# AdaLN transformer block with attention, pooling branch and product-key expert feed-forward

A Trainium2 kernel in Tile, and a series of changes to it. Each change is traced through the code, then its result is given.

The kernel lists its work as `Step` objects (gates, wide, branch, output, expert down and expert up blocks), and `run()` walks them in the order that `plan()` yields. Weight halves of 1024 columns are queued by `want`, loaded by `fill` into `raw` tiles or lent `spare` slices, handed out first in first out by `take`, and released by `give`. Most steps split weights and activations into high and low float32r parts with ScalarE and VectorE, and TensorE sums three products into PSUM; exact steps multiply the raw fp32 weights. Generators in `side` and `side2` (attention, routing, gate groups, residual) advance between a step's matmul halves and after them, while 64 of the 256 tokens go through a gathered sparse expert path. Tile places every semaphore from the order of the code and gives out slots per tag.

## The inputs

The reference program's inputs, by name, type and shape:

~~~text
x: float32 [1, 256, 2048]
c: float32 [1, 2048]
ada_w: float32 [1, 2048, 12288]
ada_b: float32 [1, 12288]
norm1_g: float32 [1, 2048]
w_in: float32 [1, 2048, 9216]
pool_mix: float32 [1, 4, 128, 128]
pool_scale: float32 [1, 512]
w_attn_branch: float32 [1, 512, 2048]
w_pool_branch: float32 [1, 512, 2048]
w_out: float32 [1, 2048, 2048]
norm2_g: float32 [1, 2048]
peer_wq: float32 [1, 2048, 2048]
peer_keys: float32 [1, 8, 2, 128, 128]
peer_down: float32 [1, 16384, 2048]
peer_up: float32 [1, 16384, 2048]
final_g: float32 [2048]
~~~

## The kernel

This version passes the check below. Parts that the changes do not touch are left out, as marked.

~~~python
from collections import deque
from contextlib import ExitStack
import numpy as np
import concourse.bass as bass
import concourse.tile as tile
from concourse import mybir
from concourse._compat import with_exitstack
F32 = mybir.dt.float32
F32R = mybir.dt.float32r
U32 = mybir.dt.uint32
AF = mybir.ActivationFunctionType
ALU = mybir.AluOpType
AX = mybir.AxisListType
P = 128
D = 2048
S = 256
KC = D // P
EPS = 1e-6
SCALE = 128 ** -0.5
WINDOWS = (2, 4, 8, 16)
NH = 8
TOPK = 16
NB = 128
HB = NB // 2
SP = 64
ND = S - SP
AB = 21
RS = 24
TG = 8
HW = 1024
RAW_BUFS = 5
HL_BUFS = 4
T1_BUFS = 11
S1_BUFS = 4
KS = 9
START_LOADS = 4 * KC + 2 * (KS + KC)
NEG = -1.0e30
CAND_N = [TOPK // (i + 1) for i in range(TOPK)]
CAND_START = [sum(CAND_N[:i]) for i in range(TOPK)]
NCAND = sum(CAND_N)
_CONST = {}
# ... lines 42 to 47 left out
NCONST = _off
COLS = {"ada_b": (0, 96), "norm1_g": (96, 16), "norm2_g": (112, 16), "final_g": (128, 16), "pool_scale": (144, 4)}
NCOLS = 148
# ... lines 51 to 53 left out
    def put(name, a):
        o, w = _CONST[name]
        c[:, o:o + w] = a
# ... lines 57 to 64 left out
    def mask(q0, nk):
        dq = (np.arange(P)[:, None] + q0) - np.arange(nk)[None, :]
        ms = []
        for win, dil in ((128, 1), (512, 4), (2048, 16)):
            ok = (dq >= 0) & (dq % dil == 0) & (dq <= win)
            ms.append(np.where(ok, f(0), f(NEG)))
        return np.concatenate(ms, 1)
# ... lines 72 to 79 left out
def peer_block_kernel(ctx: ExitStack, tc, xT_d, c_d, cols_d, const_d, ada_d, gates_d, wide_d, blk_d, mix_d, br_d,
# ... lines 81 to 83 left out
    def ext(pool):
        return ctx.enter_context(pool)
    per = ext(tc.tile_pool(name="per", bufs=1))
    wst = ext(tc.tile_pool(name="wst", bufs=3))
    big = ext(tc.tile_pool(name="big", bufs=3))
    hdram = ext(tc.tile_pool(name="hdram", bufs=1, space=bass.MemoryType.DRAM))
    psp = ext(tc.tile_pool(name="psp", bufs=8, space=bass.MemoryType.PSUM))
    def b16(shape, dtype, name, one=False):
        if one:
            return big.tile(shape, dtype, tag="one", bufs=1, name=name)
        return big.tile(shape, dtype, tag="b16", name=name)
    def psum(name):
        return psp.tile([P, 512], F32, tag="ps", name=name)
# ... lines 97 to 102 left out
    def fill():
        nonlocal issued
        while loads:
# ... lines 106 to 114 left out
            if raw is None:
                raw = wst.tile([P, HW], F32, tag="raw", bufs=RAW_BUFS, name="raw")
# ... lines 117 to 119 left out
            queue.append((raw, kind))
    def take():
        fill()
        raw, kind = queue.popleft()
        held.append(kind)
        return raw
    def give():
        use[held.popleft()] -= 1
        fill()
    def want(src, w=D):
        for i in range(0, w, HW):
            loads.append(src[:, i:i + HW])
    def split_hi(s, i):
        hw = s.w // 2
        if hw == HW:
            r = take()
        else:
            s.raw = take() if i == 0 else s.raw
            r = s.raw[:, i * hw:(i + 1) * hw]
        hi = wst.tile([P, hw], F32R, tag="hi", bufs=HL_BUFS, name="hi")
        nc.scalar.copy(hi, r)
        s.hs.append(hi)
        return r
    def split_lo(s, i, r):
        lo = wst.tile(list(r.shape), F32R, tag="lo", bufs=HL_BUFS, name="lo")
        nc.vector.tensor_sub(lo, r, s.hs[i].bitcast(F32))
        s.ls.append(lo)
        if s.w == D or i:
            give()
    def split(hi, lo, src):
        nc.scalar.copy(hi, src)
        nc.vector.tensor_sub(lo, src, hi.bitcast(F32))
    def mm3(out, wh, wl, ah, al, start, stop):
        nc.tensor.matmul(out, wh, ah, start=start, stop=False)
        nc.tensor.matmul(out, wh, al, start=False, stop=False)
        nc.tensor.matmul(out, wl, ah, start=False, stop=stop)
    def pair(ps, wh, wl, a, start, stop):
        nc.tensor.matmul(ps[:, :2 * ND], wh, a.rearrange("p s n -> p (s n)"), start=start, stop=False)
        nc.tensor.matmul(ps[:, :ND], wl, a[:, 0, :], start=False, stop=stop)
    def both_halves(ps, out):
        nc.scalar.copy(out, ps[:, ND:2 * ND])
        nc.vector.tensor_add(out, ps[:, :ND], out)
    cols = per.tile([P, -(-NCOLS // 16) * 16], F32, name="cols")[:, :NCOLS]
    ones = per.tile([P, P], F32, name="ones")
    ident = per.tile([P, P], F32, name="ident")
    iota = per.tile([P, P], F32, name="iota")
    mod = per.tile([P, 96], F32, name="mod")
    modp = per.tile([P, 2, 96], F32, name="modp")
    gs1 = per.tile([P, KC], F32, name="gs1")
    gs2 = per.tile([P, KC], F32, name="gs2")
    hT = per.tile([P, KC, S], F32, name="hT")
    x2f = hT.rearrange("p k s -> p (k s)")[:, :KC * ND].rearrange("p (k n) -> p k n", n=ND)
    cb = per.tile([P, D], F32, tag="cb", name="cb")
    def col(name, i=None):
        o, w = COLS[name]
        return cols[:, o:o + w] if i is None else cols[:, o + i:o + i + 1]
    def const(dst, name, eng):
        o, w = _CONST[name]
        eng.dma_start(dst, const_d[:, o:o + w])
    def ada_half(m, i):
        raw = take()
        nc.vector.scalar_tensor_tensor(raw, raw, 1.0, cb[:, i * HW:(i + 1) * HW], op0=ALU.mult, op1=ALU.mult,
                                       accum_out=modp[:, i, m:m + 1])
        give()
    def ada_fix(lo, hi, step=1):
        o = COLS["ada_b"][0]
        m = mod[:, lo:hi:step]
        nc.gpsimd.tensor_add(m, modp[:, 0, lo:hi:step], modp[:, 1, lo:hi:step])
        nc.gpsimd.tensor_add(m, m, cols[:, o + lo:o + hi:step])
    def gscale(dst, g, m0, lo, hi):
        nc.gpsimd.tensor_scalar(dst[:, lo:hi], mod[:, m0 + lo:m0 + hi], 1.0, None, op0=ALU.add)
        nc.gpsimd.tensor_mul(dst[:, lo:hi], dst[:, lo:hi], col(g)[:, lo:hi])
    def rstd_from(dst, tmp, ssum, between=None):
        ms, t = tmp
        nc.vector.tensor_scalar(ms, ssum, 1.0 / D, EPS, op0=ALU.mult, op1=ALU.add)
        nc.scalar.activation(dst, ms, AF.Sqrt)
        if between:
            between()
        nc.vector.reciprocal(dst, dst)
        nc.vector.scalar_tensor_tensor(t, ms, -0.5, dst, op0=ALU.mult, op1=ALU.mult)
        nc.vector.tensor_mul(t, t, dst)
        nc.vector.scalar_tensor_tensor(dst, t, 1.5, dst, op0=ALU.add, op1=ALU.mult)
    class Step:
        def __init__(self, src, mm, evac=None, w=D, ada=(), before=(), after=(), exact=False):
            self.exact = exact
            self.src, self.mm, self.evac, self.w = src, mm, evac, w
            self.ada, self.before, self.after = list(ada), list(before), list(after)
            self.hs, self.ls = [], []
            self.rows, self.ticks = 0, []
    steps = []
    side, side2, score_q = deque(), deque(), []
    late, started = deque(), set()
    def side_step(phase):
        for q in (side, side2):
            while q and (phase == 0 or q[0] in started):
                started.add(q[0])
                if next(q[0], "end") != "end":
                    break
                q.popleft()
                if phase == 1:
                    break
        for g in list(score_q):
            if next(g, "end") == "end":
                score_q.remove(g)
    def plan():
        ready = 0
        for n in range(-1, len(steps)):
            parts = ([], [])
            for part, upto in ((0, 2 * n + 4), (1, 2 * n + 5)):
                while ready < min(upto, 2 * len(steps)):
                    t, half = divmod(ready, 2)
                    if half == 0:
                        for m in steps[t].before:
                            parts[part].extend([("call", m)] if callable(m) else [("ada", m, i) for i in range(2)])
                        parts[part].append(("prep", steps[t]))
                    if not steps[t].exact:
                        parts[part].append(("half", steps[t], half))
                    ready += 1
                if part == 0 and n >= 0:
                    parts[0].extend(("ada",) + m for m in steps[n].ada)
            yield n, parts
    def act(a):
        if a[0] == "ada":
            ada_half(a[1], a[2])
        elif a[0] == "call":
            a[1]()
        elif a[0] == "prep":
            for f in a[1].after:
                f()
        else:
            split_lo(a[1], a[2], a[3] if len(a) > 3 else split_hi(a[1], a[2]))
    def run():
        for n, parts in plan():
            acts = parts[0] + parts[1]
            if n >= 0 and steps[n].exact:
                acts[:0] = [("half", steps[n], i) for i in range(2)]
            for a in acts:
                if a[0] == "ada":
                    want(ada_d[a[1]][:, a[2] * HW:(a[2] + 1) * HW], HW)
                elif a[0] == "half" and (a[2] == 0 or a[1].w == D):
                    w = min(a[1].w, HW)
                    want(a[1].src[:, a[2] * w:a[2] * w + w], w)
        want(fg_d.unsqueeze(0).to_broadcast([P, D]))
        for n, parts in plan():
            s = steps[n] if n >= 0 else None
            if n >= 1:
                first = parts[0][0] if parts[0] else None
                if first and first[0] == "half" and not (s and s.exact):
                    parts[0][0] = first + (split_hi(first[1], first[2]),)
                if steps[n - 1].evac:
                    steps[n - 1].evac()
            if s:
                s.mm(s.hs, s.ls, 0)
                side_step(0)
                s.mm(s.hs, s.ls, 1)
                s.hs, s.ls = None, None
            for a in parts[0]:
                act(a)
            while late:
                late.popleft()()
            for _ in range(s.rows if s else 0):
                sparse_step()
            if s:
                side_step(1)
                for f in s.ticks:
                    f()
            for a in parts[1]:
                act(a)
        if steps[-1].evac:
            steps[-1].evac()
    def block_step(src, act, done, N=S, both=False, **kw):
        st = {}
        def mm(hs, ls, half):
            if half == 0:
                st["ps"] = psum("blk")
            raw = take() if kw.get("exact") else None
            for r in range(8):
                k, c = half * 8 + r, slice(r * P, (r + 1) * P)
                a = act(k)
                if raw is not None:
                    nc.tensor.matmul(st["ps"][:, :ND], raw[:, c], a, start=k == 0, stop=k == KC - 1)
                elif both:
                    pair(st["ps"], hs[half][:, c], ls[half][:, c], a, k == 0, k == KC - 1)
                else:
                    mm3(st["ps"][:, :N], hs[half][:, c], ls[half][:, c], a[:, 0, :], a[:, 1, :], k == 0, k == KC - 1)
            if raw is not None:
                give()
        return Step(src, mm, (lambda: done(st.pop("ps"))) if done else None, **kw)
    pa_ctx = ExitStack()
    pa = pa_ctx.enter_context(tc.tile_pool(name="pa", bufs=2))
    pa1 = pa_ctx.enter_context(tc.tile_pool(name="pa1", bufs=1))
    def tmp1(name):
        return pa.tile([P, S], F32, tag="t1", bufs=T1_BUFS, name=name)
    crow = b16([1, D], F32, "crow", True)
    nc.scalar.dma_start(crow, c_d.unsqueeze(0))
    for q in range(4):
        nc.sync.dma_start(hT[:, 4 * q:4 * q + 4, :], xT_d[:, 4 * q:4 * q + 4, :])
    const(ones, "ones", nc.scalar)
    nc.scalar.dma_start(cols, cols_d)
    warm = b16([P, 512], F32, "warm")
    nc.vector.memset(warm, 0.0)
    tb = pa.tile([P, 4], F32, tag="st", name="tb")
    nc.scalar.activation(tb[:, 0:1], warm[:, 0:1], AF.Silu)
    pw = psum("pw")
    for i in range(3):
        nc.tensor.matmul(pw, warm[:, :P], warm, start=True, stop=True)
    nc.scalar.activation(crow, crow, AF.Silu)
    for q in range(4):
        pc = psum("pc")
        nc.tensor.matmul(pc, ones[0:1, :], crow[:, q * 512:(q + 1) * 512], start=True, stop=True)
        nc.vector.tensor_copy(cb[:, q * 512:(q + 1) * 512], pc)
    sqx = b16([P, 4, 4, S], F32, "sqx")
    for q in range(4):
        nc.scalar.activation(sqx[:, q], hT[:, 4 * q:4 * q + 4, :], AF.Square)
        if q % 2:
            nc.gpsimd.tensor_add(sqx[:, q], sqx[:, q - 1], sqx[:, q])
    nc.scalar.activation(tb[:, 0:1], ones[:, 0:1], AF.Sqrt)
    ssum = psum("ss1")
    for i in range(8):
        nc.tensor.matmul(ssum[:, :S], ones, sqx[:, 2 * (i // 4) + 1, i % 4, :], start=i == 0, stop=i == 7)
    rstd1 = pa.tile([P, S], F32, tag="rs", name="rstd1")
    XA = KC * ND // S
    xns = [per.tile([P, XA, 2, S], F32R, tag="xna", name="xna"), per.tile([P, KC - XA, 2, S], F32R, tag="xnb", name="xnb")]
    def xact(k):
        return xns[k // XA][:, k % XA]
    def norm_chunk(r, gs, m_shift, k, dst, eng, u=None):
        xf = tmp1("xf")
        first = isinstance(dst, list)
        d = dst[k // XA][:, k % XA] if first else dst[:, k]
        n = d.shape[-1]
        x = xf if first else x2f[:, k, :]
        if u is None:
            u = tmp1("u")
            eng.tensor_mul(u, hT[:, k, :], r)
        sc, sh = gs[:, k:k + 1], mod[:, m_shift + k:m_shift + k + 1]
        nc.scalar.activation(d[:, 0, :], u[:, :n], AF.Identity, bias=sh, scale=sc)
        eng.tensor_scalar(x, u[:, :n], sc, sh, op0=ALU.mult, op1=ALU.add)
        if not first:
            eng.tensor_scalar(xf[:, n:], u[:, n:], sc, sh, op0=ALU.mult, op1=ALU.add)
            eng.tensor_copy(xf[:, n - SP:n], xf[:, n:])
        eng.tensor_sub(d[:, 1, :], x, d[:, 0, :].bitcast(F32))
        return xf
    us = {}
    xraw = b16([P, 4, HW], F32, "xraw")
    spare.extend(xraw[:, i, :] for i in range(4))
    acc = []
    def new_acc():
        acc[:] = [psum(f"acc{i}") for i in range(8)]
    def fix(k):
        ada_fix(k, k + 17, 16)
        gscale(gs1, "norm1_g", 16, k, k + 1)
    def scaled(k):
        us[k] = tmp1("u")
        nc.vector.tensor_mul(us[k], hT[:, k, :], rstd1)
    def chunk(k):
        norm_chunk(rstd1, gs1, 0, k, xns, nc.vector, us.pop(k))
    def first():
        fix(0)
        rstd_from(rstd1, (tmp1("ms"), tmp1("rt")), ssum[:, :S])
        scaled(0)
    def gates_step(k):
        st, sp = k in (0, KS), k in (KS - 1, KC - 1)
        def mm(hs, ls, half):
            if half == 0 and st:
                new_acc()
            if half and sp:
                gates_out(k, range(4))
            for r in range(8):
                b = half * 8 + r
                mm3(acc[b // 2][:, (b % 2) * S:(b % 2 + 1) * S], hs[half][:, r * P:(r + 1) * P],
                    ls[half][:, r * P:(r + 1) * P], xact(k)[:, 0, :], xact(k)[:, 1, :],
                    st and b % 2 == 0, sp and b % 2 == 1)
        def prep():
            fix(k + 1)
            chunk(k)
            scaled(k + 1)
        before = [16, 0, first, 17, 1] if k == 0 else [17 + k, 1 + k]
        return Step(gates_d[k], mm, (lambda: gates_out(k, range(4, 8))) if sp else None,
                    before=before if k < KS else [], after=[prep] if k < KS else [])
    def wide_step(k):
        st, sp = k == 0, k == KC - 1
        def mm(hs, ls, half):
            if half == 0 and st:
                new_acc()
            if half and sp:
                values_out(range(4))
            for c in ((0, 1) if half == 0 else (2,)):
                o = (c % 2) * 512
                for t in range(2):
                    mm3(acc[2 * c + t], xact(k)[:, 0, t * P:(t + 1) * P], xact(k)[:, 1, t * P:(t + 1) * P],
                        hs[half][:, o:o + 512], ls[half][:, o:o + 512], st, sp)
            if half:
                for b in range(4):
                    o = 512 + b * P
                    mm3(acc[6 + b // 2][:, (b % 2) * S:(b % 2 + 1) * S], hs[1][:, o:o + P], ls[1][:, o:o + P],
                        xact(k)[:, 0, :], xact(k)[:, 1, :], st and b % 2 == 0, sp and b % 2 == 1)
        return Step(wide_d[k], mm, (lambda: wide_done()) if sp else None)
# ... lines 417 to 432 left out
    cos = pa1.tile([P, S], F32, name="cos")
    sin = pa1.tile([P, S], F32, name="sin")
    mask = pa1.tile([P, 3, S], F32, name="mask")
    mix = pa1.tile([P, 4, P], F32, name="mix")
    def load_rope():
        const(cos, "cos", nc.gpsimd)
        const(sin, "sin", nc.gpsimd)
    def load_consts():
        const(mask.rearrange("p g k -> p (g k)"), "mask", nc.gpsimd)
        const(ident, "ident", nc.gpsimd)
        const(iota, "iota", nc.gpsimd)
        nc.gpsimd.dma_start(mix, mix_d)
    steps[n0 - 4].after.append(load_rope)
    steps[n0 + 1].after.append(load_consts)
    def rope(dst, ps):
        sw, t1 = tmp1("rsw"), tmp1("rt1")
        nc.scalar.copy(sw[0:64, :], ps[64:128, :])
        nc.scalar.copy(sw[64:128, :], ps[0:64, :])
        nc.vector.tensor_mul(t1, ps, cos)
        def rest():
            nc.vector.tensor_mul(sw, sw, sin)
            nc.gpsimd.tensor_add(dst, t1, sw)
        late.append(rest)
# ... lines 456 to 458 left out
    def evacuate(dst, src, i):
        if i % 2:
            nc.vector.tensor_copy(dst, src)
        else:
            nc.scalar.copy(dst, src)
    def gates_out(k, banks):
        if "g" not in big_t:
            big_t["g"] = b16([P, 16, S], F32, "gsp", True)
        for i in banks:
            dst = big_t["g"][:, 2 * i:2 * i + 2, :].rearrange("p b s -> p (b s)")
            if k < KS:
                evacuate(dst, acc[i], i)
            else:
                nc.vector.tensor_add(dst, dst, acc[i])
        if k == KC - 1 and 7 in banks:
            side.append(gates_sigmoid())
    def gates_sigmoid():
        for i in range(4):
            g = big_t["g"][:, 4 * i:4 * i + 4, :]
            nc.scalar.activation(g, g, AF.Sigmoid)
            for b in range(4):
                sgs[divmod(4 * i + b, 2)] = g[:, b, :]
            yield
    def values_out(banks):
        if "v" not in big_t:
            big_t["v"] = b16([P, 2, 1536], F32, "v")
        for i in banks:
            c, t = divmod(i, 2)
            evacuate(big_t["v"][:, t, c * 512:(c + 1) * 512], acc[i], i)
    def qk_of(j):
        if "qk" not in big_t:
            big_t["qk"] = b16([P, 2, 6, S], F32, "qk")
        return big_t["qk"][:, j % 2]
    def wide_done():
        values_out(range(4, 6))
        for b in range(4):
            rope(qk_of(0)[:, b, :], acc[6 + b // 2][:, (b % 2) * S:(b % 2 + 1) * S])
    def get_yp():
        if not yp:
            yp["t"] = b16([P, 2, 4, 2, S], F32R, "yp")
        return yp["t"]
    def attention(j):
        qk, v = qk_of(j), big_t["v"]
        yT = get_yp()[:, 0]
        for c in range(2):
# ... lines 504 to 511 left out
            sm = pa.tile([P, 768], F32, tag="sm", name="sm")
# ... lines 513 to 519 left out
            st = pa.tile([P, 4], F32, tag="st", name="st")
# ... lines 521 to 535 left out
            pt = pa1.tile([P, 768], F32, tag="pt", name="pt")
# ... lines 537 to 580 left out
        def done(ps, g=g):
            p0 = tmp1("p0")
            nc.scalar.copy(p0, ps[:, :S])
            side2.append(pool_side(g, p0))
# ... lines 585 to 588 left out
            def done(ps, j=j, b=b):
                rope(qk_of(j)[:, b, :], ps[:, :S])
                if b == 5:
                    late.append(lambda: side.append(attention(j)))
# ... lines 593 to 595 left out
    def gate_steps(c):
        nonlocal nb
        out = []
        for b in range(2):
            def done(ps, b=b):
                sg = tmp1("sg")
                nc.scalar.activation(sg, ps[:, :S], AF.Sigmoid)
                sgs[c, b] = sg
            out.append(block_step(blk_d[nb], xact, done))
            nb += 1
        return out
    def branch_step(c):
        st = {}
        def mm(hs, ls, half):
            if half == 0:
                st["ps"] = psum("br")
            act = yp["t"][:, half]
            for r in range(4):
                mm3(st["ps"][:, half * S:(half + 1) * S], hs[half][:, r * P:(r + 1) * P],
                    ls[half][:, r * P:(r + 1) * P], act[:, r, 0, :], act[:, r, 1, :], r == 0, r == 3)
# ... lines 616 to 646 left out
    def table(func):
        t = pp["st"] if "st" in pp else pa.tile([P, 4], F32, tag="st", name="tb")
        nc.scalar.activation(t[:, 0:1], ones[:, 0:1], func)
    hsp = hdram.tile([P, KC, S], F32, name="hsp")
    sqs = pa.tile([P, S], F32, tag="rs", name="sqs")
    aT = []
    AN = S + 2
# ... lines 654 to 660 left out
        def rest():
            nc.vector.scalar_tensor_tensor(a[:, r, 1, :S], hT[:, c, :], g, a[:, r, 0, :S].bitcast(F32),
                                           op0=ALU.mult, op1=ALU.subtract)
# ... lines 664 to 675 left out
    for c in range(KC):
        steps.append(block_step(wout_d[c], lambda k: mgd[k // 8][:, k % 8],
                                lambda ps, c=c: wo_done(c, ps)))
    order = list(range(32, 48)) + list(range(64, 80)) + list(range(48, 64))
    order = [(m, i) for m in order for i in range(2)]
    todo = deque(order)
    span = steps[n0:w0 + 13]
    total, seen = sum(t.w for t in span), 0
    for t in span:
        seen += t.w
        while len(order) - len(todo) < seen * len(order) // total:
            t.ada.append(todo.popleft())
    steps[w0 + 2].ticks.append(lambda: table(AF.Sqrt))
    def fix_mods():
        ada_fix(32, 48)
        ada_fix(64, 80)
        gscale(gs2, "norm2_g", 64, 0, KC)
    assert all(m[0] in range(48, 64) for s in steps[w0 - 1:] for m in s.ada)
    steps[w0].after.append(fix_mods)
    def fix_shift():
        ada_fix(48, 64)
        for q in range(2):
            a = aT[q]
            s8 = mod[:, 48 + 8 * q:56 + 8 * q].unsqueeze(2).to_broadcast([P, 8, 2])
            nc.scalar.copy(a[:, :, 0, S:AN], s8)
            nc.vector.tensor_sub(a[:, :, 1, S:AN], s8, a[:, :, 0, S:AN].bitcast(F32))
    x2 = {}
    TV, TI = [], []
    def norm2_stats(sq_last):
# ... lines 705 to 708 left out
        rstd2 = x2["r"] = pa.tile([P, S], F32, tag="rs", name="rstd2")
        rstd_from(rstd2, (tmp1("ms"), tmp1("rt")), ps[:, :S])
        x2["t"] = per.tile([P, KC, 2, ND], F32R, tag="xna", name="xn2")
        x2["rows"] = per.tile([P, D], F32, tag="xnb", name="rows2")
        xfs = []
        def rows(k):
            if k % 4 == 0:
                x2["xt"] = psum("xt")
            nc.tensor.transpose(x2["xt"][:, k % 4 * P:(k % 4 + 1) * P], xfs[k][:, ND - SP:], ident)
            if k % 4 == 3:
                nc.scalar.copy(x2["rows"][:, (k - 3) * P:(k + 1) * P], x2["xt"])
# ... lines 720 to 743 left out
    def scores(hp, ps):
# ... lines 745 to 750 left out
        qT, sh = tmp1("qT"), pa.tile([P, 2], F32, tag="qsh", name="qsh")
# ... lines 752 to 775 left out
    def route():
        pk, pk2, pg = pp["pk"], pp["pk2"], pp["pg"]
        def s1(name):
            return pk2.tile([P, TOPK, TOPK], F32, tag="s1", bufs=S1_BUFS, name=name)
        stt = pk.tile([P, 2, TOPK], F32, name="stt")
        const(stt[:, 0, :], "start", nc.gpsimd)
        const(stt[:, 1, :], "dstart", nc.gpsimd)
        pp["rt"] = RT = [pk.tile([P, ND], F32, name=f"rt{i}") for i in range(3)]
        for t in range(2):
            yield
            tv = TV[t].rearrange("p (h s) k -> p h s k", s=2)
            cand = pg.tile([P, NH, NCAND], F32, tag="gst", name="cand")
# ... lines 788 to 795 left out
            four = pg.tile([P, 4, NH, TOPK], F32, tag="o1", bufs=4, name="four")
            cv, gt, pos, d1 = (four[:, i] for i in range(4))
            e = pg.tile([P, 3, NH, TOPK], F32, tag="o2", bufs=4, name="e12")
            ti = pg.tile([P, NH, 2, TOPK], F32, tag="o2", bufs=4, name="tif")
            cp = pg.tile([P, NH, TOPK], U32, tag="o1", bufs=4, name="cp")
            for h in range(0, NH, 4):
                tmp = s1("tmpc").rearrange("p a b -> p (a b)")
                top16([(cv[:, h + i, :], cp[:, h + i, :], cand[:, h + i, :], tmp[:, i * 64:i * 64 + NCAND])
                       for i in range(4)])
                if h == 0:
                    yield
                    yield
            gz = pk.tile([P, NH, 4], F32, tag="gz", name="gz")
            nc.vector.tensor_tensor(gt, cv, cv[:, :, 0:1].to_broadcast([P, NH, TOPK]), op=ALU.subtract)
            nc.scalar.activation(gt, gt, AF.Exp)
            nc.vector.tensor_copy(pos, cp)
# ... lines 812 to 815 left out
            yield
            nc.vector.reduce_sum(gz[:, :, 0:1], gt, axis=AX.X)
            nc.vector.reciprocal(gz[:, :, 1:2], gz[:, :, 0:1])
            nc.vector.tensor_mul(gz[:, :, 2:3], gz[:, :, 0:1], gz[:, :, 1:2])
            nc.vector.tensor_scalar(gz[:, :, 2:3], gz[:, :, 2:3], -1.0, 2.0, op0=ALU.mult, op1=ALU.add)
            nc.vector.tensor_mul(gz[:, :, 1:2], gz[:, :, 1:2], gz[:, :, 2:3])
            nc.vector.tensor_tensor(gt, gt, gz[:, :, 1:2].to_broadcast([P, NH, TOPK]), op=ALU.mult)
            def row(a):
                return a.unsqueeze(1).to_broadcast([P, TOPK, TOPK])
            def each(a):
                return a.unsqueeze(2).to_broadcast([P, TOPK, TOPK])
# ... lines 827 to 861 left out
    NG = ND // TG
    half_state = [dict(A=[], evac=0, g=0), dict(A=[], evac=0, g=NG)]
    gdram = ext(tc.tile_pool(name="gdram", bufs=1, space=bass.MemoryType.DRAM))
    g2d = gdram.tile([P, NG, HB, TG], F32, name="g2d")
    NA = -(-HB // AB)
    def get_A(hs, q):
        while len(hs["A"]) <= q:
            n = min(AB, HB - AB * len(hs["A"]))
            if n == AB:
                hs["A"].append(b16([P, NG, n, TG], F32, "A"))
            else:
                tail = hT.rearrange("p k s -> p (k s)")[:, KC * ND:KC * ND + NG * n * TG]
                hs["A"].append(tail.rearrange("p (g n u) -> p g n u", n=n, u=TG))
        return hs["A"][q]
    def load_gates(n, q, parts=4):
        def load(g):
            a = get_A(half_state[1], q)
            nc.sync.dma_start(a[:, g], g2d[:, g, q * AB:q * AB + a.shape[2], :])
        for i in range(parts):
            g = slice(i * NG // parts, (i + 1) * NG // parts)
            steps[n + i].ticks.append(lambda g=g: load(g))
    def gate_groups():
        hs = half_state[0]
        pk2 = pp["pg"]
        i1, i2, gt = pp["rt"]
        HG = TG // 2
        def onehots(g):
            out = []
            for b in range(2):
                t0 = g * TG + b * HG
                o1 = pk2.tile([P, HG, P], F32, tag="o1", bufs=4, name="o1")
                o2 = pk2.tile([P, HG, P], F32, tag="o2", bufs=4, name="o2")
                nc.vector.tensor_tensor(o2, iota.unsqueeze(1).to_broadcast([P, HG, P]),
                                        i2[:, t0:t0 + HG].unsqueeze(2).to_broadcast([P, HG, P]), op=ALU.is_equal)
                for u in range(HG):
                    nc.vector.tensor_scalar(o1[:, u, :], iota, i1[:, t0 + u:t0 + u + 1], gt[:, t0 + u:t0 + u + 1],
                                            op0=ALU.is_equal, op1=ALU.mult)
                out.append((o1, o2))
            return out
        yield
        ohs = [onehots(0)]
        yield
        yield
        ohs.append(onehots(1))
        yield
        for g in range(NG):
            gps = []
            for o1, o2 in ohs.pop(0):
                gp = psum("gps")
                for u in range(HG):
                    nc.tensor.matmul(gp[:, u * P:(u + 1) * P], o2[:, u, :], o1[:, u, :], start=True, stop=True)
                gps.append(gp.rearrange("p (u i) -> p i u", i=P))
            yield
            n = hs["evac"]
            gst = pk2.tile([P, HB, TG], F32, tag="gst", name="gst")
            for b, gv in enumerate(gps):
                us = slice(b * HG, (b + 1) * HG)
                for q in range(NA):
                    lo, hi = q * AB, min(q * AB + AB, HB)
                    mid = min(max(n, lo), hi)
                    dst = get_A(hs, q)[:, g, :, us]
                    if mid > lo:
                        nc.vector.tensor_mul(dst[:, :mid - lo, :], gv[:, lo:mid, :], dst[:, :mid - lo, :])
                    if hi > mid:
                        nc.scalar.copy(dst[:, mid - lo:, :], gv[:, mid:hi, :])
                nc.scalar.copy(gst[:, :, us], gv[:, HB:, :])
            nc.scalar.dma_start(g2d[:, g], gst)
            hs["g"] = g + 1
            yield
            if g + 2 < NG:
                ohs.append(onehots(g + 2))
            yield
    def h_done(half, bl, ps):
        hs = half_state[half]
        dst = get_A(hs, bl // AB)[:, :, bl % AB, :]
        n = hs["g"]
        if n:
            hsum = pp["pk2"].tile([P, NG, TG], F32, tag="s1", bufs=S1_BUFS, name="hsum")
            src = hsum
            if half:
                both_halves(ps, hsum.rearrange("p g u -> p (g u)"))
            else:
                src = ps[:, :ND].rearrange("p (g u) -> p g u", u=TG)
            nc.scalar.activation(hsum, src, AF.Gelu)
            if n < NG:
                nc.scalar.copy(dst[:, n:], hsum[:, n:])
            late.append(lambda: nc.vector.tensor_mul(dst[:, :n], hsum[:, :n], dst[:, :n]))
        else:
            nc.scalar.activation(dst, ps[:, :ND].rearrange("p (g u) -> p g u", u=TG), AF.Gelu)
        hs["evac"] = bl + 1
    def room(where=None):
        spare.clear()
        if where == "h":
            f = hT.rearrange("p k s -> p (k s)")
            spare.extend(f[:, i * HW:(i + 1) * HW] for i in range(KC * ND // HW))
        elif where:
            spare.extend(wst.tile([P, HW], F32, tag="hi", bufs=HL_BUFS, name="spare") for _ in range(HL_BUFS))
    def open_late():
        pa_ctx.close()
        pp["pk"] = ext(tc.tile_pool(name="pk", bufs=1))
        pp["pk2"] = ext(tc.tile_pool(name="pk2", bufs=2))
        pp["ctx"] = ExitStack()
        pp["pg"] = pp["ctx"].enter_context(tc.tile_pool(name="pg", bufs=2))
        side.append(route())
    def x2act(k):
        return x2["t"][:, k]
    def up_step(half, bl, oc):
        hs = half_state[half]
        st = {}
        def prep():
            assert hs["g"] == NG
            src = hs["A"][bl // AB][:, :, bl % AB, :]
            a = pp["pk2"].tile([P, 2 * ND], F32R, tag="a2", bufs=3, name="a2")
            nc.scalar.copy(a[:, :ND].rearrange("p (g u) -> p g u", u=TG), src)
            for n0, n, o in ((0, P, P + 2 * SP), (P, SP, ND)):
                nc.vector.tensor_sub(a[:, o:o + n].rearrange("p (g u) -> p g u", u=TG), src[:, n0 // TG:(n0 + n) // TG],
                                     a[:, n0:n0 + n].rearrange("p (g u) -> p g u", u=TG).bitcast(F32))
            st["a"] = a
        def mm(h_, l_, part):
            if bl == 0 and part == 0:
                oc.extend(psum(f"oc{i}") for i in range(8))
            a, last = st["a"], half == 1 and bl == HB - 1
            if last and part == 0:
                return
            def go(q, t, low):
                o, c = oc[2 * q + t], slice((q % 2) * 512, (q % 2 + 1) * 512)
                w = (l_ if low else h_)[q // 2][:, c]
                st_, sp_ = bl == 0 and not low, low and bl == HB - 1
                if t:
                    nc.tensor.matmul(o, a[:, P:P + 2 * SP], w, start=st_, stop=sp_)
                else:
                    nc.tensor.matmul(o, a[:, :P], w, start=st_, stop=sp_)
                    if not low:
                        nc.tensor.matmul(o, a[:, P + 2 * SP:], w, start=False, stop=False)
            if last:
                order = [(q, t, low) for t in (1, 0) for q in range(4) for low in (False, True)]
            else:
                order = [(q, t, low) for low in (False, True) for q in (2 * part, 2 * part + 1) for t in range(2)]
            for o in order:
                go(*o)
        return Step(up_d[half * HB + bl], mm, after=[prep])
    sp = {}
    NP = P // 2
    table_rows = {"down": rows_d, "up": up_d.rearrange("b p d -> (b p) d")}
    def sparse_picks(i1, i2, scratch, gt):
        pk = pp["pk"]
        sp["idx"] = pk.tile([P, NP], U32, name="spidx")
        sp["g"] = pk.tile([P, NP], F32, name="spg")
        sp["h"] = pk.tile([P, NP], F32, name="sph")
        nc.vector.scalar_tensor_tensor(scratch, i1, float(P), i2, op0=ALU.mult, op1=ALU.add)
        for dst, a in ((sp["h"], scratch), (sp["g"], gt)):
            nc.scalar.copy(dst[:SP], a[SP:, :NP])
            nc.scalar.copy(dst[SP:], a[SP:, NP:])
        nc.vector.tensor_copy(sp["idx"], sp["h"])
        gather(0)
        gather(1)
    def gather(j):
        rows = b16([P, 2, D], F32, "rows", True) if "rows" not in sp else sp["rows"]
        sp["rows"] = rows
        nc.gpsimd.indirect_dma_start(rows[:, j % 2, :], None, table_rows["down" if j < NP else "up"],
                                     bass.IndirectOffsetOnAxis(sp["idx"][:, j % NP:j % NP + 1], 0))
    def sparse_step():
        j = sp.get("j", 0)
        if j == 2 * NP:
            return
        sp["j"] = j + 1
        r = sp["rows"][:, j % 2, :]
        a, h = x2["rows"], sp["h"]
        if j < NP:
            nc.vector.scalar_tensor_tensor(r, r, 1.0, a, op0=ALU.mult, op1=ALU.mult, accum_out=h[:, j:j + 1])
            if j == NP - 1:
                nc.scalar.activation(h, h, AF.Gelu)
                nc.vector.tensor_mul(h, h, sp["g"])
        elif j == NP:
            nc.vector.tensor_scalar_mul(a, r, h[:, 0:1])
        else:
            nc.vector.scalar_tensor_tensor(a, r, h[:, j - NP:j - NP + 1], a, op0=ALU.mult, op1=ALU.add)
        if j + 2 < 2 * NP:
            gather(j + 2)
        elif j == 2 * NP - 1:
            fin["rows"] = r = sp["rows"][:, 0, :]
            nc.scalar.copy(r[SP:], a[:SP])
            for q in range(4):
                c = slice(q * 512, (q + 1) * 512)
                late.append(lambda c=c: nc.vector.tensor_add(r[SP:, c], r[SP:, c], a[SP:, c]))
    fin = {}
    def fold(dst, ps):
        nc.scalar.copy(dst, ps[SP:])
        nc.vector.tensor_add(dst, ps[:SP], dst)
    def keep(oc):
        pp["ctx"].close()
        pp["pf"] = ext(tc.tile_pool(name="pf", bufs=1))
        fin["acc"] = pp["pf"].tile([P, 2, D], F32, name="acc")
        for q in range(4):
            c = slice(q * 512, (q + 1) * 512)
            evacuate(fin["acc"][:, 0, c], oc[2 * q], q)
            fold(fin["acc"][:SP, 1, c], oc[2 * q + 1])
    def gate_row():
        ada_fix(80, 96)
        row = gdram.tile([KC, P], F32, name="g2row")
        nc.gpsimd.dma_start(row.rearrange("k p -> p k"), mod[:, 80:96])
        fin["g2b"] = per.tile([P, D], F32, tag="cb", name="g2b")
        nc.gpsimd.dma_start(fin["g2b"], row.rearrange("k p -> (k p)").unsqueeze(0).to_broadcast([P, D]))
    def residual():
        g2b = fin["g2b"]
        yield
        for t in range(2):
            for q in range(4):
                acc = fin["acc"][:, t, q * 512:(q + 1) * 512]
                pt = psum("hpt")
                for i in range(4):
                    nc.tensor.transpose(pt[:, i * P:(i + 1) * P], hT[:, 4 * q + i, t * P:(t + 1) * P], ident)
                yield
                n = SP if t else P
                nc.vector.tensor_mul(acc[:n], acc[:n], g2b[:n, q * 512:(q + 1) * 512])
                nc.vector.tensor_add(acc[:n], acc[:n], pt[:n])
                if t:
                    nc.scalar.copy(acc[SP:], pt[SP:])
                yield
    for half in range(2):
        n0 = len(steps)
        for bl in range(HB):
            steps.append(block_step(down_d[half * HB + bl], x2act if half else lambda k: x2f[:, k, :],
                                    lambda ps, half=half, bl=bl: h_done(half, bl, ps), both=half == 1, exact=half == 0))
        if half == 0:
            for m in range(2 * KC):
                steps[n0 - 12 + m].ada.append((80 + m // 2, m % 2))
            steps[n0 + 1].ticks.append(lambda: room("split"))
            steps[n0 + 2].ticks.append(open_late)
            steps[n0 + 5].ticks.append(lambda: side.append(gate_groups()))
            steps[n0 + 22].ticks.append(gate_row)
            steps[n0 + HB - 8].ticks.append(lambda: room())
        oc = []
        for bl in range(HB):
            steps.append(up_step(half, bl, oc))
        if half == 0:
            steps[-1].evac = lambda oc=oc: keep(oc)
    for q in range(NA - 2):
        load_gates(n0 - HB + AB * (q + 1) + 1, q)
    load_gates(n0 + 18, NA - 2)
    load_gates(n0 + 24, NA - 1, 1)
    share = [0.95] * (HB - RS) + [0.47] * HB + [0.42] * HB + [0.55] * (HB - 4)
    total, seen = sum(share), 0.0
    for i, w in enumerate(share):
        n = int(seen / total * 2 * NP + 1e-6)
        seen += w
        steps[n0 - 2 * HB + RS + i].rows = int(seen / total * 2 * NP + 1e-6) - n
    steps[n0 - HB + 1].ticks.append(lambda: room("h"))
    steps[n0 - 8].ticks.append(lambda: room())
    steps[n0 + 26].ticks.append(lambda: room("h"))
    for q in range(4):
        steps[n0 + 2 + 2 * q].ticks.append(lambda c=slice(4 * q, 4 * q + 4): nc.sync.dma_start(hT[:, c, :], hsp[:, c, :]))
    steps[n0 + 10].ticks.append(lambda: side.append(residual()))
    run()
    pk, pk2 = pp["pk"], pp["pk2"]
    small = pk.tile([P, 2, 8], F32, name="small")
    acc, g2b = fin["acc"], fin["g2b"]
    fgb = [take() for _ in range(D // HW)]
    nc.scalar.activation(small[:, 0, 7:8], ones[:, 0:1], AF.Sqrt)
    for t in (1, 0):
        for q in range(4):
            c = slice(q * 512, (q + 1) * 512)
            tmp = b16([P, 512], F32, "fin")
            src = oc[2 * q + t]
            if t:
# ... lines 1127 to 1134 left out
        for q in range(4):
            c = slice(q * 512, (q + 1) * 512)
            nc.vector.scalar_tensor_tensor(acc[:, t, c], acc[:, t, c], sm[:, 5:6], fgb[q // 2][:, (q % 2) * 512:(q % 2 + 1) * 512], op0=ALU.mult, op1=ALU.mult)
            (nc.sync if q % 2 else nc.scalar).dma_start(out_d[t, :, c], acc[:, t, c])
def _blocks(w, cols):
    return np.ascontiguousarray(np.stack(
        [w[:, c:c + P].reshape(KC, P, P).transpose(1, 0, 2).reshape(P, D) for c in cols]))
def prepare(inputs):
# ... lines 1143 to 1145 left out
    AW = 1536
    def colpack(t):
        return t.reshape(-1, P).T
# ... lines 1149 to 1161 left out
    C = np.ascontiguousarray
# ... lines 1163 to 1181 left out
def finish(o):
    return np.ascontiguousarray(o.reshape(1, S, D))
def kernel(**inputs):
# ... lines 1185 to 1188 left out
    for name, arr in prepare(inputs).items():
        arrays[f"in_{name}_dram"] = arr
        args.append(nc.dram_tensor(f"in_{name}_dram", arr.shape, mybir.dt.from_np(arr.dtype),
                                   kind="ExternalInput").ap())
    out = nc.dram_tensor("out_0_dram", (2, P, D), F32, kind="ExternalOutput").ap()
# ... lines 1194 to 1198 left out
~~~

## The check

Each version is built for the chip and then run in the instruction-level simulator with its race detector on. The run must end, and the outputs must be finite and agree with the reference within bounds. A version can fail by a data race (a PSUM bank conflict among them), a semaphore race, a deadlock, NaN or inf, wrong values, a read of memory that it has not written, or a refusal by the build. The simulator fills memory that was never written with NaN and refuses most reads of bytes that still belong to an earlier tile. Tile gives a tile its slot at its first write; tiles of one tag take their slots in the order in which the code first writes them, while other ready work may be reordered; a deadlock over slots is found when the kernel is built.

## Change 1, to the kernel above

~~~diff
--- before.py
+++ after.py
@@ -685,7 +685,7 @@
         seen += t.w
         while len(order) - len(todo) < seen * len(order) // total:
             t.ada.append(todo.popleft())
-    steps[w0 + 2].ticks.append(lambda: table(AF.Sqrt))
+    steps[w0 + 2].tick = lambda: table(AF.Sqrt)
     def fix_mods():
         ada_fix(32, 48)
         ada_fix(64, 80)
@@ -805,7 +805,7 @@
                 if h == 0:
                     yield
                     yield
-            gz = pk.tile([P, NH, 4], F32, tag="gz", name="gz")
+            gz = pk.tile([P, NH, 3], F32, tag="gz", name="gz")
             nc.vector.tensor_tensor(gt, cv, cv[:, :, 0:1].to_broadcast([P, NH, TOPK]), op=ALU.subtract)
             nc.scalar.activation(gt, gt, AF.Exp)
             nc.vector.tensor_copy(pos, cp)
~~~

The change assigns the table(AF.Sqrt) lambda to a tick attribute of steps[w0 + 2] instead of appending it to ticks, and narrows the gz tile from four columns to three. Two things are to be checked: whether every result is independent of that table(AF.Sqrt) call, which run() reaches only through s.ticks, and whether every access to gz stays within columns 0 to 2.

`run()` calls what a step carries with `for f in s.ticks:`. `Step` is an ordinary class, so `steps[w0 + 2].tick = lambda: table(AF.Sqrt)` only adds an attribute which that loop does not visit. `table` activates `ones[:, 0:1]` into column 0 of a scratch tile `t` and returns nothing. `rstd_from` issues its own `nc.scalar.activation(dst, ms, AF.Sqrt)`. The ScalarE page of the Trainium skill states that the back end puts a table load before every activation that needs one. Losing the call moves a table load and changes no value.

`gz` is now `[P, NH, 3]`. `reduce_sum` writes `gz[:, :, 0:1]`, `reciprocal` writes `1:2` from it, and `tensor_mul` writes `2:3` from both. The `tensor_scalar` rewrites `2:3`, the next `tensor_mul` rewrites `1:2`, and `gt` is scaled by `1:2`. The highest slice printed ends at 3, and each column is written before it is read. A row of three fp32 values keeps every start a multiple of 4 bytes. The fourth column carried nothing here.

Verdict: it passes the check.

Result: the version passed the check.

## Change 2, to the kernel above

~~~diff
--- before.py
+++ after.py
@@ -252,7 +252,8 @@
         for n, parts in plan():
             acts = parts[0] + parts[1]
             if n >= 0 and steps[n].exact:
-                acts[:0] = [("half", steps[n], i) for i in range(2)]
+                pre = int(n >= 1 and parts[0] != [] and parts[0][0][0] == "half")
+                acts[pre:pre] = [("half", steps[n], i) for i in range(2)]
             for a in acts:
                 if a[0] == "ada":
                     want(ada_d[a[1]][:, a[2] * HW:(a[2] + 1) * HW], HW)
@@ -264,7 +265,7 @@
             s = steps[n] if n >= 0 else None
             if n >= 1:
                 first = parts[0][0] if parts[0] else None
-                if first and first[0] == "half" and not (s and s.exact):
+                if first and first[0] == "half":
                     parts[0][0] = first + (split_hi(first[1], first[2]),)
                 if steps[n - 1].evac:
                     steps[n - 1].evac()
~~~

The change lets run() issue the leading split_hi ahead of the previous evac on exact steps too, and moves that half's load ahead of the exact step's own loads. Two things are to be checked: whether the want() order in acts equals the order of take() calls, and whether give() keeps held and use consistent while split_hi's raw is still unread by split_lo.

`plan()` puts half 1 of step n+1 at the head of `parts[0]`, and only if that step is not exact. The exact steps are the 64 down blocks of half 0, followed by `up_step`, so the new branch fires once, at block 63. There `pre` is 1, and the loads are queued as up half 1, the two halves of block 63, then the rest. `run()` takes in that order: `split_hi` before `evac`, one `take()` in each half of `mm`, then the remaining acts. Both sides test n >= 1 and a leading "half", so they agree.

`held` goes 1 after the early take, 2 and 1 in each half of `mm`, then 0 at `split_lo`'s `give()`. The gives in `mm` pop the early entry's kind first. `room()` emptied `spare` at block 56, and blocks 57 to 62 take twelve halves, more than the nine buffers (5 `raw`, 4 lent) in flight, so every kind held is the same. A load issued meanwhile gets a new `raw` tile, and Tile frees the early one only after `split_lo` reads it.

Verdict: it passes the check.

Result: the version passed the check.

## Change 3, to the kernel above

This one passes the check and is taken as given; a later change starts from it.

~~~diff
--- before.py
+++ after.py
@@ -230,7 +230,8 @@
                     t, half = divmod(ready, 2)
                     if half == 0:
                         for m in steps[t].before:
-                            parts[part].extend([("call", m)] if callable(m) else [("ada", m, i) for i in range(2)])
+                            parts[part].extend([("call", m)] if callable(m) else [("ada",) + m] if isinstance(m, tuple)
+                                               else [("ada", m, i) for i in range(2)])
                         parts[part].append(("prep", steps[t]))
                     if not steps[t].exact:
                         parts[part].append(("half", steps[t], half))
@@ -359,9 +360,10 @@
             eng.tensor_copy(xf[:, n - SP:n], xf[:, n:])
         eng.tensor_sub(d[:, 1, :], x, d[:, 0, :].bitcast(F32))
         return xf
-    us = {}
-    xraw = b16([P, 4, HW], F32, "xraw")
-    spare.extend(xraw[:, i, :] for i in range(4))
+    us, xfs1 = {}, {}
+    for n in ("xraw", "xraw2"):
+        xraw = b16([P, 4, HW], F32, n)
+        spare.extend(xraw[:, i, :] for i in range(4))
     acc = []
     def new_acc():
         acc[:] = [psum(f"acc{i}") for i in range(8)]
@@ -372,7 +374,7 @@
         us[k] = tmp1("u")
         nc.vector.tensor_mul(us[k], hT[:, k, :], rstd1)
     def chunk(k):
-        norm_chunk(rstd1, gs1, 0, k, xns, nc.vector, us.pop(k))
+        xfs1[k] = norm_chunk(rstd1, gs1, 0, k, xns, nc.vector, us.pop(k))
     def first():
         fix(0)
         rstd_from(rstd1, (tmp1("ms"), tmp1("rt")), ssum[:, :S])
@@ -384,18 +386,30 @@
                 new_acc()
             if half and sp:
                 gates_out(k, range(4))
+            raw = take() if k < KS else None
             for r in range(8):
-                b = half * 8 + r
-                mm3(acc[b // 2][:, (b % 2) * S:(b % 2 + 1) * S], hs[half][:, r * P:(r + 1) * P],
-                    ls[half][:, r * P:(r + 1) * P], xact(k)[:, 0, :], xact(k)[:, 1, :],
-                    st and b % 2 == 0, sp and b % 2 == 1)
+                b, c = half * 8 + r, slice(r * P, (r + 1) * P)
+                o = acc[b // 2][:, (b % 2) * S:(b % 2 + 1) * S]
+                start, stop = st and b % 2 == 0, sp and b % 2 == 1
+                if raw is not None:
+                    nc.tensor.matmul(o, raw[:, c], xfs1[k], start=start, stop=stop)
+                else:
+                    mm3(o, hs[half][:, c], ls[half][:, c], xact(k)[:, 0, :], xact(k)[:, 1, :], start, stop)
+            if raw is not None:
+                give()
         def prep():
-            fix(k + 1)
+            if k == 1:
+                fix(1)
+            if k:
+                fix(k + 1)
             chunk(k)
             scaled(k + 1)
-        before = [16, 0, first, 17, 1] if k == 0 else [17 + k, 1 + k]
+        if k == 0:
+            before = [(16, 0), (0, 0), (16, 1), (0, 1), 17, first]
+        else:
+            before = ([1] if k == 1 else []) + [17 + k, 1 + k]
         return Step(gates_d[k], mm, (lambda: gates_out(k, range(4, 8))) if sp else None,
-                    before=before if k < KS else [], after=[prep] if k < KS else [])
+                    before=before if k < KS else [], after=[prep] if k < KS else [], exact=k < KS)
     def wide_step(k):
         st, sp = k == 0, k == KC - 1
         def mm(hs, ls, half):
~~~

## Change 4, on top of change 1

~~~diff
--- before.py
+++ after.py
@@ -159,7 +159,7 @@
     def both_halves(ps, out):
         nc.scalar.copy(out, ps[:, ND:2 * ND])
         nc.vector.tensor_add(out, ps[:, :ND], out)
-    cols = per.tile([P, -(-NCOLS // 16) * 16], F32, name="cols")[:, :NCOLS]
+    cols = per.tile([P, NCOLS], F32, name="cols")
     ones = per.tile([P, P], F32, name="ones")
     ident = per.tile([P, P], F32, name="ident")
     iota = per.tile([P, P], F32, name="iota")
@@ -200,12 +200,12 @@
         nc.vector.tensor_mul(t, t, dst)
         nc.vector.scalar_tensor_tensor(dst, t, 1.5, dst, op0=ALU.add, op1=ALU.mult)
     class Step:
-        def __init__(self, src, mm, evac=None, w=D, ada=(), before=(), after=(), exact=False):
+        def __init__(self, src, mm, evac=None, w=D, ada=(), before=(), after=(), tick=None, exact=False):
             self.exact = exact
             self.src, self.mm, self.evac, self.w = src, mm, evac, w
-            self.ada, self.before, self.after = list(ada), list(before), list(after)
+            self.ada, self.before, self.after, self.tick = list(ada), list(before), list(after), tick
             self.hs, self.ls = [], []
-            self.rows, self.ticks = 0, []
+            self.rows = 0
     steps = []
     side, side2, score_q = deque(), deque(), []
     late, started = deque(), set()
@@ -281,8 +281,8 @@
                 sparse_step()
             if s:
                 side_step(1)
-                for f in s.ticks:
-                    f()
+                if s.tick:
+                    s.tick()
             for a in parts[1]:
                 act(a)
         if steps[-1].evac:
@@ -873,13 +873,9 @@
                 tail = hT.rearrange("p k s -> p (k s)")[:, KC * ND:KC * ND + NG * n * TG]
                 hs["A"].append(tail.rearrange("p (g n u) -> p g n u", n=n, u=TG))
         return hs["A"][q]
-    def load_gates(n, q, parts=4):
-        def load(g):
-            a = get_A(half_state[1], q)
-            nc.sync.dma_start(a[:, g], g2d[:, g, q * AB:q * AB + a.shape[2], :])
-        for i in range(parts):
-            g = slice(i * NG // parts, (i + 1) * NG // parts)
-            steps[n + i].ticks.append(lambda g=g: load(g))
+    def load_gates(q):
+        a = get_A(half_state[1], q)
+        nc.sync.dma_start(a, g2d[:, :, q * AB:q * AB + a.shape[2], :])
     def gate_groups():
         hs = half_state[0]
         pk2 = pp["pg"]
@@ -949,13 +945,6 @@
         else:
             nc.scalar.activation(dst, ps[:, :ND].rearrange("p (g u) -> p g u", u=TG), AF.Gelu)
         hs["evac"] = bl + 1
-    def room(where=None):
-        spare.clear()
-        if where == "h":
-            f = hT.rearrange("p k s -> p (k s)")
-            spare.extend(f[:, i * HW:(i + 1) * HW] for i in range(KC * ND // HW))
-        elif where:
-            spare.extend(wst.tile([P, HW], F32, tag="hi", bufs=HL_BUFS, name="spare") for _ in range(HL_BUFS))
     def open_late():
         pa_ctx.close()
         pp["pk"] = ext(tc.tile_pool(name="pk", bufs=1))
@@ -1056,15 +1045,14 @@
             c = slice(q * 512, (q + 1) * 512)
             evacuate(fin["acc"][:, 0, c], oc[2 * q], q)
             fold(fin["acc"][:SP, 1, c], oc[2 * q + 1])
-    def gate_row():
+    def residual():
         ada_fix(80, 96)
         row = gdram.tile([KC, P], F32, name="g2row")
         nc.gpsimd.dma_start(row.rearrange("k p -> p k"), mod[:, 80:96])
-        fin["g2b"] = per.tile([P, D], F32, tag="cb", name="g2b")
-        nc.gpsimd.dma_start(fin["g2b"], row.rearrange("k p -> (k p)").unsqueeze(0).to_broadcast([P, D]))
-    def residual():
-        g2b = fin["g2b"]
-        yield
+        g2b = fin["g2b"] = per.tile([P, D], F32, tag="cb", name="g2b")
+        nc.gpsimd.dma_start(g2b, row.rearrange("k p -> (k p)").unsqueeze(0).to_broadcast([P, D]))
+        for _ in range(4):
+            yield
         for t in range(2):
             for q in range(4):
                 acc = fin["acc"][:, t, q * 512:(q + 1) * 512]
@@ -1084,34 +1072,33 @@
             steps.append(block_step(down_d[half * HB + bl], x2act if half else lambda k: x2f[:, k, :],
                                     lambda ps, half=half, bl=bl: h_done(half, bl, ps), both=half == 1, exact=half == 0))
         if half == 0:
-            for m in range(2 * KC):
-                steps[n0 - 12 + m].ada.append((80 + m // 2, m % 2))
-            steps[n0 + 1].ticks.append(lambda: room("split"))
-            steps[n0 + 2].ticks.append(open_late)
-            steps[n0 + 5].ticks.append(lambda: side.append(gate_groups()))
-            steps[n0 + 22].ticks.append(gate_row)
-            steps[n0 + HB - 8].ticks.append(lambda: room())
+            steps[n0 + 2].tick = open_late
+            steps[n0 + 5].tick = lambda: side.append(gate_groups())
         oc = []
         for bl in range(HB):
             steps.append(up_step(half, bl, oc))
+            if half == 0 and bl % AB == 1 and bl > AB:
+                steps[-1].tick = lambda q=bl // AB - 1: load_gates(q)
         if half == 0:
             steps[-1].evac = lambda oc=oc: keep(oc)
-    for q in range(NA - 2):
-        load_gates(n0 - HB + AB * (q + 1) + 1, q)
-    load_gates(n0 + 18, NA - 2)
-    load_gates(n0 + 24, NA - 1, 1)
+    steps[n0].tick = lambda: load_gates(NA - 2)
+    steps[n0 + 24].tick = lambda: load_gates(NA - 1)
     share = [0.95] * (HB - RS) + [0.47] * HB + [0.42] * HB + [0.55] * (HB - 4)
     total, seen = sum(share), 0.0
     for i, w in enumerate(share):
         n = int(seen / total * 2 * NP + 1e-6)
         seen += w
         steps[n0 - 2 * HB + RS + i].rows = int(seen / total * 2 * NP + 1e-6) - n
-    steps[n0 - HB + 1].ticks.append(lambda: room("h"))
-    steps[n0 - 8].ticks.append(lambda: room())
-    steps[n0 + 26].ticks.append(lambda: room("h"))
-    for q in range(4):
-        steps[n0 + 2 + 2 * q].ticks.append(lambda c=slice(4 * q, 4 * q + 4): nc.sync.dma_start(hT[:, c, :], hsp[:, c, :]))
-    steps[n0 + 10].ticks.append(lambda: side.append(residual()))
+    def room(on):
+        spare.clear()
+        if on:
+            f = hT.rearrange("p k s -> p (k s)")
+            spare.extend(f[:, i * HW:(i + 1) * HW] for i in range(KC * ND // HW))
+    steps[n0 - HB + 1].tick = lambda: room(True)
+    steps[n0 - 8].tick = lambda: room(False)
+    steps[n0 + 26].tick = lambda: room(True)
+    steps[n0 + 1].tick = lambda: nc.sync.dma_start(hT, hsp)
+    steps[n0 + 4].tick = lambda: side.append(residual())
     run()
     pk, pk2 = pp["pk"], pp["pk2"]
     small = pk.tile([P, 2, 8], F32, name="small")
~~~

The change replaces the ticks list with a single tick per step, loads gates and hT in whole transfers, folds gate_row into residual, and removes the ada appends for 80 to 95. Two things are to be checked: whether residual finishes reading hT before load_gates(NA - 1) and room(True) reuse it, and whether modp columns 80 to 95 are written before ada_fix(80, 96) reads them.

`steps[n0 + 4].tick` appends `residual()` to `side`, and each step calls `side_step(0)` and `side_step(1)`, one `next` each. The generator yields 4 times and then twice for each of 8 (t, q) pairs, 20 in all, so calls 1 to 21 run from n0 + 5 to n0 + 15. The last transposes of `hT` are in call 19, at n0 + 14. `load_gates(NA - 1)` is at n0 + 24 and `room(True)` at n0 + 26, so their writes follow in the code and Tile holds them behind the reads.

`modp` is filled one column half at a time by `accum_out=modp[:, i, m:m + 1]` in `ada_half`. The start phase serves columns 0 to 31, and `order` lists 32 to 47, 64 to 79 and 48 to 63. Columns 80 to 95 came from `steps[n0 - 12 + m].ada.append((80 + m // 2, m % 2))`, 32 halves, which the diff deletes.

The first `next` on `residual` runs `ada_fix(80, 96)`. Its first `tensor_add` reads `modp[:, 0, 80:96]` and `modp[:, 1, 80:96]`, which hold nothing. The residual gate would be built from values that no `ada_half` computed.

Verdict: it reads memory that it has not written, or goes out of bounds.

Result: the version read memory that it had not written, or went out of bounds.

~~~text
RuntimeError: Attempt to read data for sbuf tensor modp_76 (id: 11) accessed memory that's uninitialized
~~~

## Change 5, on top of change 3

~~~diff
--- before.py
+++ after.py
@@ -325,15 +325,20 @@
     for i in range(3):
         nc.tensor.matmul(pw, warm[:, :P], warm, start=True, stop=True)
     nc.scalar.activation(crow, crow, AF.Silu)
+    pcs = []
     for q in range(4):
         pc = psum("pc")
         nc.tensor.matmul(pc, ones[0:1, :], crow[:, q * 512:(q + 1) * 512], start=True, stop=True)
-        nc.vector.tensor_copy(cb[:, q * 512:(q + 1) * 512], pc)
+        pcs.append(pc)
+        if q < 2:
+            nc.vector.tensor_copy(cb[:, q * 512:(q + 1) * 512], pc)
     sqx = b16([P, 4, 4, S], F32, "sqx")
     for q in range(4):
         nc.scalar.activation(sqx[:, q], hT[:, 4 * q:4 * q + 4, :], AF.Square)
         if q % 2:
             nc.gpsimd.tensor_add(sqx[:, q], sqx[:, q - 1], sqx[:, q])
+    for q in (2, 3):
+        nc.scalar.copy(cb[:, q * 512:(q + 1) * 512], pcs[q])
     nc.scalar.activation(tb[:, 0:1], ones[:, 0:1], AF.Sqrt)
     ssum = psum("ss1")
     for i in range(8):
~~~

The change keeps all four pc tiles in a list, copies the first two to cb on nc.vector as before, and copies the last two on nc.scalar after the Square activations. Two things are to be checked: whether the psp slots suffice with four pc tiles live beside pw and ssum, and whether cb's upper half is written before ada_half reads it.

`psp` has `bufs=8` for the one tag `"ps"`, and each tile is one 2 KiB bank. Before `run()` the code first writes `pw`, four `pc` tiles and `ss1`, six tiles for eight slots. `pc` 2 and 3 now live until the two `nc.scalar.copy` calls, which stand after the `Square` activations. Those activations need the `hT` loads and the `sqx` slot, and neither waits on a PSUM tile. The eight `acc` tiles of `new_acc()` are first written in the first gates step, and they wait for copies and reads that need nothing from `acc`. The chain runs one way, so no slot wait closes.

`ada_half` reads `cb[:, i * HW:(i + 1) * HW]`. Half 0 is columns 0 to 1023, from q = 0 and 1 on VectorE; half 1 is 1024 to 2047, from q = 2 and 3 on ScalarE. All four copies are written before `run()`, which issues every `ada_half`, so Tile makes the i = 1 readers wait for ScalarE's copies. ScalarE may read PSUM, as the Trainium skill's PSUM page states, and the copy is fp32 to fp32.

Verdict: it passes the check.

Result: the version passed the check.

## Change 6, on top of change 1

~~~diff
--- before.py
+++ after.py
@@ -159,7 +159,7 @@
     def both_halves(ps, out):
         nc.scalar.copy(out, ps[:, ND:2 * ND])
         nc.vector.tensor_add(out, ps[:, :ND], out)
-    cols = per.tile([P, -(-NCOLS // 16) * 16], F32, name="cols")[:, :NCOLS]
+    cols = per.tile([P, NCOLS], F32, name="cols")
     ones = per.tile([P, P], F32, name="ones")
     ident = per.tile([P, P], F32, name="ident")
     iota = per.tile([P, P], F32, name="iota")
@@ -685,7 +685,7 @@
         seen += t.w
         while len(order) - len(todo) < seen * len(order) // total:
             t.ada.append(todo.popleft())
-    steps[w0 + 2].tick = lambda: table(AF.Sqrt)
+    steps[w0 + 2].ticks.append(lambda: table(AF.Sqrt))
     def fix_mods():
         ada_fix(32, 48)
         ada_fix(64, 80)
@@ -990,13 +990,13 @@
                 if t:
                     nc.tensor.matmul(o, a[:, P:P + 2 * SP], w, start=st_, stop=sp_)
                 else:
-                    nc.tensor.matmul(o, a[:, :P], w, start=st_, stop=sp_)
-                    if not low:
-                        nc.tensor.matmul(o, a[:, P + 2 * SP:], w, start=False, stop=False)
+                    nc.tensor.matmul(o, a[:, :P], w, start=st_, stop=False)
+                    if low:
+                        nc.tensor.matmul(o, a[:, P + 2 * SP:], h_[q // 2][:, c], start=False, stop=sp_)
             if last:
                 order = [(q, t, low) for t in (1, 0) for q in range(4) for low in (False, True)]
             else:
-                order = [(q, t, low) for low in (False, True) for q in (2 * part, 2 * part + 1) for t in range(2)]
+                order = [(q, t, low) for q in (2 * part, 2 * part + 1) for t in range(2) for low in (False, True)]
             for o in order:
                 go(*o)
         return Step(up_d[half * HB + bl], mm, after=[prep])
~~~

The change drops the padding of cols, returns table(AF.Sqrt) to ticks, and in up_step issues the low-part activation product after the l_ product, with a new matmul order. Two things are to be checked: whether each oc bank receives every product once, with its only start first and its stop last, and whether cols at NCOLS width covers every column slice read from it.

In `up_step`, `a[:, :P]` is the high part of tokens 0 to 127, `a[:, P + 2 * SP:]` their low part, and `a[:, P:P + 2 * SP]` both parts of the other 64. For t = 0 the bank now receives high times `h_`, then high times `l_`, then low times `h_[q // 2][:, c]`: the same three products, once each. For t = 1 it receives `h_`, then `l_`. The new list keeps `low` False directly before True for each (q, t), and the two parts cover q 0, 1 and q 2, 3.

`st_` is true only for block 0 with `low` False, the first matmul into the bank. `sp_` needs `low` and block 63; at t = 0 it sits on the third product and at t = 1 on the second, the last in each. Each `oc` tile is a whole bank, so one start clears no other group.

`COLS` ends with `pool_scale` at 144, width 4, so every slice stops at 148, which is `NCOLS`. The tile has the shape that the padded slice had. `table(AF.Sqrt)` in `ticks` writes one scratch column from `ones`.

Verdict: it passes the check.

Result: the version passed the check.
